# A change to a kernel

A Trainium2 kernel in raw Bass. Each change is traced through the code before it is run; then its result is given, and at the end why.

## The inputs

From the reference program:

~~~python
D_MODEL = 1024
BATCH = 1
SEQ = 512
DEPTH = 2
N_A_LAYERS = DEPTH // 2
N_B_LAYERS = DEPTH - N_A_LAYERS
D_FF = 4 * D_MODEL
NORM_EPS = 1e-6
CHUNK = 128
SGU_WIDTH = D_MODEL
SGU_GROUPS = 8
SGU_GROUP_DIM = SGU_WIDTH // SGU_GROUPS
N_HEADS = 16
N_KV_HEADS = 4
HEADS_PER_GROUP = N_HEADS // N_KV_HEADS
HEAD_DIM = D_MODEL // N_HEADS
CMP_BLOCK = 32
CMP_STRIDE = 16
CMP_HIDDEN = 4 * HEAD_DIM
SEL_BLOCK = 64
N_SELECT = 16
WINDOW = 512
Q_BLOCK = 16
N_BRANCH = 3
FORCE_SCORE = 1e4
DEPTH_2 = 1
D_MIX = D_MODEL
SB_HEADS = 8
SB_HEAD_DIM = 64
SB_WIDTH = SB_HEADS * SB_HEAD_DIM
DF_HEADS = 4
DF_HEAD_DIM = 64
DF_V_DIM = 2 * DF_HEAD_DIM
DF_QK_WIDTH = DF_HEADS * 2 * DF_HEAD_DIM
DF_WIDTH = DF_HEADS * DF_V_DIM
IN_COLS = 4 * SB_WIDTH + 2 * DF_QK_WIDTH + 2 * DF_WIDTH
BLOCK_Q = 128
EPS = 1e-6
_drawn_inputs = setup_inputs
def setup_inputs(seed=0):
    out = dict(first_inputs(seed))
    for name, value in second_inputs(seed + 1).items():
        if name != "x":
            out[name + "_2"] = value
    return out
def setup_inputs(seed=0):
    import zlib
    import numpy as np
    out = dict(_drawn_inputs(seed))
    spreads = {}
    factors = {'a_ln_b': 3.959,
     'cmp_b1': 6.476,
     'cmp_b2': 3.415,
     'norm_g_2': 8.0,
     'b_ada_2': 8.0,
     'q_norm_g_2': 8.0,
     'k_norm_g_2': 8.0,
     'lambda_q1_2': 4.761,
     'lambda_k1_2': 8.0,
     'lambda_q2_2': 64.0,
     'lambda_k2_2': 64.0,
     'subln_g_2': 36.606}
    for name, (base, spread) in spreads.items():
        noise = np.random.default_rng([zlib.crc32(name.encode()), seed]).standard_normal(out[name].shape)
        drawn = base * np.exp(spread * noise) if base else spread * noise
        out[name] = __import__('jax').numpy.asarray(drawn.astype(out[name].dtype))
    for name, factor in factors.items():
        out[name] = (out[name] * factor).astype(out[name].dtype)
    return out
~~~

## The kernel

This version passes the check below. Parts that the changes do not touch are left out, as marked.

~~~python
import math
import numpy as np
import concourse.bass as bass
from concourse import mybir
F32 = mybir.dt.float32
F32R = mybir.dt.float32r
BF16 = mybir.dt.bfloat16
ALU = mybir.AluOpType
ACT = mybir.ActivationFunctionType
AX_X = mybir.AxisListType.X
RADD = bass.bass_isa.ReduceOp.add
P = 128
T, D = 512, 1024
TT = T // P
KT = D // P
# ... lines 16 to 19 left out
FLOOR = -1e25
HEADS, GROUPS, HD = 16, 4, 64
CMP, CMP_STRIDE, CMP_BLOCK = 31, 16, 32
# ... lines 23 to 30 left out
        self.chunk = self.group = self.mod = self.gate = self.tile = 0
# ... lines 32 to 52 left out
def program(nc, x, c, ada_w, ada_b, norm_g, a_w_in, a_ln_g, a_ln_b, a_w_s, a_b_s, a_w_out, kv_ada_w,
# ... lines 54 to 63 left out
    X, _ = sb("X", [P, TT, D])
# ... lines 65 to 67 left out
    HIDh, o_hid = sb("HIDh", [P, KT, T], F32R)
    HIDl, o_hidl = sb("HIDl", [P, KT, T], F32R)
    RAW, o_raw = sb("RAW", [P, 4, 2048])
    WL = at("WL", [P, 4, 2048], F32R, o_raw)
    WH, o_w = sb("WH", [P, 4, 2048], F32R)
    MRAW, o_mraw = sb("MRAW", [P, 2, 4, 512])
    MACC, o_macc = sb("MACC", [P, 512])
    MROW, _ = sb("MROW", [P, 512])
    GB, _ = sb("GB", [P, 2, 512])
    GATE, o_gate = sb("GATE", [P, 3, D])
    RB, o_rb = sb("RB", [P, 2, 512])
    SQ, _ = sb("SQ", [P, 2, 512])
    IDENT, _ = sb("IDENT", [P, P])
    C1, _ = sb("C1", [P, PAR1])
    C02, _ = sb("C02", [P, P + PAR2])
    MCOL, _ = sb("MCOL", [P, P])
    AB, _ = sb("AB", [P, 2, 8])
    AB2, _ = sb("AB2", [P, 2, 8])
    SCT, _ = sb("SCT", [P, 2, 8])
    CS, _ = sb("CS", [P, 8])
    ST, _ = sb("ST", [P, 3, 8])
    EPST, _ = sb("EPST", [P, 1])
    GT, o_gt = sb("GT", [P, TT, GROUPS * 4 * 3])
    SM, _ = sb("SM", [P, 48])
    NS, _ = sb("NS", [P, 2, TT])
    ONES, _ = sb("ONES", [P, 1])
# ... lines 94 to 108 left out
    E2 = at("E2", [P, 2, KT, 256], F32, o_y)
    QT = at("QT", [P, KT, T], F32, o_y)
    GROW = at("GROW", [48, T], F32, o_rb + 4096)
    KDh = at("KDh", [P, 2, GROUPS, T], F32R, o_ht)
    KDl = at("KDl", [P, 2, GROUPS, T], F32R, o_ht + 16384)
    VT = at("VT", [P, 2, TT, GROUPS * HD], F32, o_macc)
    R = at("R", [P, 2, GROUPS, T // 2], F32, o_rb)
    CW1 = [at("CW1k", [P, 16, 256], F32, o_mraw), at("CW1v", [P, 16, 256], F32, o_hid)]
    RP = at("RP", [P, 2, 2, 8, GROUPS, CMP], F32, o_hid + 16384)
    w_at = [o_w]
    def scratch(name, shape, dt=F32):
        t = at(name, shape, dt, w_at[0])
        w_at[0] += -(-int(np.prod(shape[1:])) * 4 // 32) * 32
        assert w_at[0] <= o_w + 32768
# ... lines 123 to 139 stand in the diff
    SQT, SKT, SV, SG, DQ, DK, DG, DV = second
    SBH, SBL = at("SBH", [P, 4, T], F32R, o_hid), at("SBL", [P, 4, T], F32R, o_hid + 8192)
    DSQ = [at(f"DSQ{i}", [P, T], F32, o_mraw + 2048 * i if i < 7 else o_macc) for i in range(8)]
    LAM = at("LAM", [P, 4, HD], F32, o_macc)
    SLP = at("SLP", [P, 8], F32, o_gt)
    SP_ = [at(f"SP{e}", [P, 1280], F32, o_w + 16384 + 5120 * e) for e in range(2)]
    AZ = [at("AZ0", [P, 1280], F32, o_w + 26624), at("AZ1", [P, 1280], F32, o_gate + 7168)]
    SPH = [at(f"SPH{e}", [P, 1280], F32R, o_w + 16384 + 5120 * e) for e in range(2)]
    SPL = [at("SPL0", [P, 1280], F32R, o_w + 26624), at("SPL1", [P, 1280], F32R, o_gate + 7168)]
    LOWER, LOWER_L = (at(n, [P, 768], dt, o_macc + 2048) for n, dt in (("LOWER", F32), ("LOWER_L", F32R)))
    LOWER_H = at("LOWER_H", [P, 640], F32R, o_macc + 5120)
    TRI, NON = (at(n, [P, P], F32R, o_rb + 2048 + 512 * i) for i, n in enumerate(("TRI", "NON")))
    MS, IDS = (at(n, [P, P], BF16, o_rb + 3072 + 256 * i) for i, n in enumerate(("MS", "IDS")))
    BONE = at("BONE", [P, P], F32, o_rb + 3584)
    ZK = SQ
# ... lines 155 to 162 left out
    PS = nc.alloc_psum_tensor("PS", [P, 8, 512], F32)
    def sem(name):
        return nc.alloc_semaphore(name)
    par1_in, par_in, ws_in, ln_in, bs_in = (sem(n) for n in ("par1_in", "par_in", "ws_in", "ln_in", "bs_in"))
    x_in = [sem(f"x_in{tt}") for tt in range(TT)]
    pool_c, ones_c = sem("pool_consts"), sem("ones")
    w_in = [sem(f"w_in{s}") for s in range(4)]
    w_hi, w_lo, w_used = sem("w_hi"), sem("w_lo"), sem("w_used")
    m_in = [sem("m_in0"), sem("m_in1")]
    m3_in, w_first = [sem("m3_in0"), sem("m3_in1")], sem("w_first")
    m_acc, m_red, m_c, m_post, gb_in = (sem(n) for n in ("m_acc", "m_red", "m_c", "m_post", "gb_in"))
    full, ev_a, ev_d = sem("full"), sem("ev_a"), sem("ev_d")
    tile_hi, tile_rdy = sem("tile_hi"), sem("tile_rdy")
    cols, act_c, coef = sem("cols"), sem("act_c"), sem("coef")
    n_sq, n_sd, n_rs, n_y, n_x, n_xn, n_full = (sem(n) for n in (
        "n_sq", "n_sd", "n_rs", "n_y", "n_x", "n_xn", "n_full"))
    coef0, x_raw, x_ev = sem("first_coefs"), sem("x_raw"), sem("x_scaled")
    mix_t, mix_w, mix_b, mix_e, mix_cr = (sem("mix_" + n) for n in (
        "turned", "weights", "bias", "bias_moved", "bias_ready"))
    relu_rdy, relu_sq = sem("relu_rdy"), sem("relu_sq")
    n_s1, n_bi, n_g1, n_ev, n_e2, t2_hi, t2_rdy = (sem(n) for n in (
        "n_first_sum", "n_first_bias", "n_first_gated", "n_turned", "n_turned2", "tile2_hi", "tile2_rdy"))
    ln_st, ln_sd, ln_v, mix_c = sem("ln_st"), sem("ln_sd"), sem("ln_v"), sem("mix_c")
    cw0_in = sem("cw0_in")
# ... lines 187 to 195 stand in the diff
    z_r, z_a, z_pv, z_f, z_oh, z_ol = (sem("sb_" + n) for n in ("rem", "a", "pv", "gated", "out_hi", "out_lo"))
    lam_in, lam_c, dn_sq, dn_ss, dn_sd, dn_r, dn_n = (sem("df_" + n) for n in (
        "lam_in", "lam", "sq", "ss", "sd", "r", "n"))
    d_sl, d_sa, d_sb, d_sc, d_nm, d_ex, d_rc, d_nr, d_t, d_pt, d_pv, d_o = (sem("d_" + n) for n in (
        "slope", "staged_a", "staged_b", "scores", "negmax", "exp", "recip", "diff", "turned", "pt", "pv", "out"))
    d_sq, d_ss, d_sd, d_rs, d_on, d_ot, d_f = (sem("d_o_" + n) for n in (
        "sq", "ss", "sd", "rs", "on", "turned", "gated"))
    pool_passed, sync_passed = sem("pool_passed"), sem("sync_passed")
    out_rdy, out_done = sem("out_rdy"), sem("out_done")
    def cols_of(w, at_, n=512):
        return w.rearrange("(k p) n -> p k n", p=P)[:, :, bass.ds(at_, n)]
# ... lines 207 to 242 left out
        def mod(which, chunk, gate=None, meanwhile=(None, None)):
# ... lines 244 to 302 left out
        n.chunk = 2
# ... lines 304 to 373 left out
    def pool_program(pool):
# ... lines 375 to 382 left out
        pool.memset(IDENT[:], 0.0).then_inc(pool_c, 1)
        pool.memset(EPST[:], EPS).then_inc(pool_c, 1)
        pool.memset(ONES[:], 1.0).then_inc(ones_c, 1)
        pool.wait_ge(pool_c, 2)
        pool.affine_select(out=IDENT[:], in_=IDENT[:], compare_op=ALU.not_equal, fill=1.0, base=0,
                           pattern=[[-1, P]], channel_multiplier=1).then_inc(pool_c, 1)
        pool.wait_ge(ws_in, 16)
        pool.affine_select(out=WSR[:], in_=WSR[:], compare_op=ALU.is_ge, fill=0.0, base=0,
                           pattern=[[0, 8], [-1, P]], channel_multiplier=1).then_inc(pool_c, 1)
# ... lines 392 to 395 left out
        pool.tensor_tensor(flat(MIXC[:]), flat(MIXC[:]), flat(BS[:]), ALU.add).then_inc(mix_cr, 1)
        for _ in range(6):
            mod()
        for _ in range(18):
            mod()
        pool.wait_ge(full, 4 * group_of["compress"])
        pool.memset(MD[:], 0.0).then_inc(pool_c, 1)
# ... lines 403 to 413 stand in the diff
            s, q = slice(HD * e, HD * e + HD), 2 * (pair % 2) + e
            if e:
                pool.wait_ge(a_sh, 2 * pair + 1)
            pool.tensor_copy(QS[s, q, :], QT[s, pair, :]).then_inc(a_sh, 1)
            pool.wait_ge(a_sh, 2 * pair + e + 1)
        def stage_lo(pair, e):
            s, o, q = slice(HD * e, HD * e + HD), slice(HD * (1 - e), HD * (1 - e) + HD), 2 * (pair % 2) + e
            pool.wait_ge(a_sh, 2 * pair + 2)
# ... lines 422 to 452 stand in the diff
        pool.memset(TRI[:].bitcast(F32), -1.0).then_inc(pool_c, 1)
        pool.memset(NON[:].bitcast(F32), -1.0).then_inc(pool_c, 1)
        pool.memset(MS[:], 0.0).then_inc(pool_c, 1)
        pool.memset(IDS[:], 0.0).then_inc(pool_c, 1)
        pool.wait_ge(pool_c, 15)
        pool.affine_select(out=TRI[:], in_=TRI[:].bitcast(F32), compare_op=ALU.is_ge, fill=0.0, base=0,
                           pattern=[[-1, P]], channel_multiplier=1).then_inc(pool_c, 1)
        pool.affine_select(out=MS[:], in_=MS[:], compare_op=ALU.is_ge, fill=NEG, base=-1,
                           pattern=[[1, P]], channel_multiplier=-1).then_inc(pool_c, 1)
        pool.affine_select(out=IDS[:], in_=IDS[:], compare_op=ALU.not_equal, fill=1.0, base=0,
                           pattern=[[-1, P]], channel_multiplier=1).then_inc(pool_c, 1)
        pool.iota(MBF[:], pattern=[[1, 512]], base=-384, channel_multiplier=-1,
                  allow_small_or_imprecise_dtypes=True).then_inc(pool_c, 1)
        for h in range(DF_HEADS):
            pool.memset(SLP[:, h:h + 1], 2.0 ** (-8.0 * (h + 1) / DF_HEADS)).then_inc(pool_c, 1)
        pool.wait_ge(pool_c, 23)
        pool.affine_select(out=MBF[:], in_=MBF[:], compare_op=ALU.is_ge, fill=NEG, base=384,
                           pattern=[[-1, 512]], channel_multiplier=1).then_inc(pool_c, 1)
        pool.wait_ge(pool_c, 24)
        pool.tensor_copy(MB[:], MBF[:]).then_inc(pool_c, 1)
        pool.memset(BONE[:], 0.0).then_inc(pool_c, 1)
        pool.wait_ge(pool_c, 26)
# ... lines 475 to 488 left out
        def stage_df(half, head):
            staged = (d_sa, d_sb)[half]
            for e in range(2):
                s, c_ = slice(HD * e, HD * e + HD), slice(256 * half, 256 * half + 256)
                pool.tensor_copy(FQ[s, e, c_], DQ[s, head, c_]).then_inc(staged, 1)
                pool.wait_ge(staged, 3 * head + 1 + e)
            pool.tensor_scalar(SID[:, half, :], IDENT[:], SLP[:, head:head + 1], None, ALU.mult
                               ).then_inc(staged, 1)
            pool.wait_ge(staged, 3 * head + 3)
        pool.wait_ge(z_r, 3 * SB_HEADS)
        pool.memset(FQ[:], 0.0).then_inc(pool_c, 1)
        pool.wait_ge(pool_c, 29)
        pool.wait_ge(dn_n, 1)
        stage_df(0, 0)
        stage_df(1, 0)
        pool.wait_ge(dn_n, 4)
        for h in range(1, DF_HEADS):
# ... lines 506 to 521 stand in the diff
        return [("P", 0), ("P", 1), ("N", 0), ("P", 2), ("N", 1), ("P", 3), ("N", 2), ("N", 3)] if post \
            else [("N", tt) for tt in range(TT)]
    def act_program(act):
        n = Count()
        jobs, firsts, xs, norms = [0], [0], [0], [0]
        def width(u):
            return 4 * 48 if u // 2 == GATE_CHUNK else 2048
        def hi(u):
            act.wait_ge(w_in[u % 4], 16 * (u // 4 + 1))
            act.activation(WH[:, wslot(u), 0:width(u)], RAW[:, u % 4, 0:width(u)], ACT.Copy).then_inc(w_hi, 1)
        def split_next():
            hi(2 * n.chunk + 2)
            hi(2 * n.chunk + 3)
        def chunk(evict, split=True):
            if split:
                split_next()
            for b in range(4):
                if evict is not None:
# ... lines 540 to 549 left out
        def scaled(k, src, done):
            if k >= 2:
                act.wait_ge(tile_rdy, k - 1)
            act.activation(RB[:, k % 2, :], src, ACT.Identity, scale=AB[:, 0, k:k + 1],
                           bias=AB[:, 1, k:k + 1]).then_inc(done, 1)
        def head():
            for tt in range(TT):
                act.wait_ge(x_in[tt], 16)
                if tt >= 1:
                    act.wait_ge(n_sd, tt)
                squares(X[:, tt, :], ST[:, 0, tt:tt + 1], n_sq)
                act.wait_ge(n_sq, tt + 1)
                root(tt, ST[:, 0, tt:tt + 1], EPST[:])
            hi(0)
            act.wait_ge(coef0, 1)
            for k in range(4):
                act.wait_ge(full, 4 + k + 1)
                scaled(k, PS[:, k, :], ev_a)
            hi(2)
            for k in range(4):
                act.wait_ge(full, 8 + k + 1)
                act.activation(XR[:, k, :], PS[:, k, :], ACT.Copy).then_inc(x_raw, 1)
            act.wait_ge(mix_t, 2)
            for i in range(2):
                act.activation(WST[:, 4 * i:4 * i + 4, :].rearrange("p g t -> p (g t)"), PS[:, i, :], ACT.Copy
                               ).then_inc(mix_w, 1)
            hi(1)
            act.wait_ge(mix_b, 1)
            for i in range(2):
                act.activation(MIXC[:, 4 * i:4 * i + 4, :].rearrange("p g t -> p (g t)"), PS[:, 2 + i, :], ACT.Copy
                               ).then_inc(mix_e, 1)
            act.wait_ge(coef0, 2)
            act.wait_ge(x_raw, 4)
            for k in range(4, KT):
                scaled(k, XR[:, k - 4, :], x_ev)
            act.wait_ge(m_acc, 32)
            hi(3)
            n.group = 3
            n.tile = 8
        def norm(from_psum, second=False):
# ... lines 590 to 626 left out
            def turned(h, k):
# ... lines 628 to 632 left out
                act.activation(RQ[:, i % 4, :], ps, ACT.Identity, scale=AB[:, 0, k:k + 1],
                               bias=AB[:, 1, k:k + 1]).then_inc(n_ev, 1)
# ... lines 635 to 674 left out
        act.activation(ST[:, 1, 0:TT], SM[:, 0:2 * TT].rearrange("p (t m) -> p t m", m=2)[:, :, 1], ACT.Sqrt,
                       scale=1.0, bias=EPST[:]).then_inc(ln_sd, 1)
# ... lines 677 to 716 left out
        def queries(b, ps):
            if b == 0:
                act.wait_ge(t2_rdy, 16)
            act.activation(QT[:, b, :], ps, ACT.Copy, scale=0.125).then_inc(ev_a, 1)
# ... lines 721 to 735 left out
        def kv_br(br):
            def evict(b, ps):
# ... lines 738 to 743 left out
                else:
                    t0 = 2 * (b - 2)
                    act.activation(VT[:, br, t0:t0 + 2, :].rearrange("p t d -> p (t d)"), ps, ACT.Copy
# ... lines 747 to 750 left out
        chunk(kv_br(1), split=False)
        for j in range(2):
# ... lines 753 to 755 left out
            for mo in range(2):
                act.activation(HC[:, mo, :], PS[:, 2 * j + mo, 0:GROUPS * CMP], ACT.Gelu_apprx_tanh,
                               bias=C1[:, C_B1 + 2 * j + mo:C_B1 + 2 * j + mo + 1]).then_inc(hc_r, 1)
            if j == 0:
                act.wait_ge(kc_f, 1)
                act.wait_ge(pool_c, 8)
                act.activation(KCF[:, :, 0:CMP], PS[:, 4, 0:GROUPS * CMP].rearrange("p (g c) -> p g c", c=CMP),
# ... lines 763 to 806 stand in the diff
        chunk(to(lambda b: SQT[:, b, :], scale=0.125))
        chunk(to(lambda b: SKT[:, b, :]))
        def hi_two(u):
            if u % 2 == 0:
                act.wait_ge(w_used, u // 2)
            else:
                act.wait_ge(full, 4 * CHUNK_GROUP[(u - 3) // 2] + 4)
            hi(u)
# ... lines 815 to 817 left out
        def sb_exp(h, part):
            f, t, _ = SB_PART[part]
            act.wait_ge(z_az, 2 * h + part + 1)
            act.activation(AZ[h % 2][:, f:t], AZ[h % 2][:, f:t], ACT.Exp).then_inc(z_e, 1)
        def sb_log(h, part):
            f, t, _ = SB_PART[part]
            act.wait_ge(z_e, 2 * h + part + 1)
            act.activation(AZ[h % 2][:, f:t], AZ[h % 2][:, f:t], ACT.Ln, bias=1.0).then_inc(z_l, 1)
# ... lines 826 to 891 left out
        n.group, n.chunk = 67, OUT_CHUNK
        act.wait_ge(z_pv, SB_HEADS)
        def df_exps(n_):
            for u in (2 * n_, 2 * n_ + 1):
                d = u % 6
                L = P * (n_ % TT + 1)
# ... lines 898 to 900 left out
                act.activation(DB[d][:, 0:L], PS[:, u % 4, 0:L], ACT.Exp, bias=SM[:, u % 4:u % 4 + 1],
                               accum_out=SM[:, 4 + u % 4:5 + u % 4]).then_inc(d_ex, 1)
        def df_copy(n_):
            L = P * (n_ % TT + 1)
# ... lines 905 to 925 left out
        chunk(None, split=False)
# ... lines 927 to 935 left out
    def dve_program(dve):
# ... lines 937 to 940 left out
        def lo(u, at_=None):
# ... lines 942 to 991 left out
        def chunk(evict, mods=(), split=True, posted=False):
# ... lines 993 to 1075 left out
        def norm(row, sets, from_psum, mods=()):
# ... lines 1077 to 1231 left out
        def mixer_out(row, sets, mods=()):
# ... lines 1233 to 1286 left out
        chunk(None, split=False)
# ... lines 1288 to 1296 left out
        def kv_br(br):
            def evict(b, ps):
                i = 2 * br + b
                if b < 2:
                    dve.wait_ge(k_hi, i + 1)
                    for e in range(2):
                        s, h = slice(HD * e, HD * e + HD), 2 * b + e
                        dve.tensor_tensor(KDl[s, br, h, :], ps[s, :], KDh[s, br, h, :].bitcast(F32),
                                          ALU.subtract).then_inc(k_lo, 1)
# ... lines 1306 to 1312 left out
        chunk(kv_br(1), split=False)
# ... lines 1314 to 1316 left out
        for j in range(2):
            for half in range(2):
                for h in range(GROUPS):
                    pos = C02[:, P + Q_POS + 16 * j + 8 * half:P + Q_POS + 16 * j + 8 * half + 8]
                    dve.tensor_tensor(RP[:, j, half, :, h, :],
                                      R[:, j, h, :].rearrange("p (c m) -> p m c", m=8)[:, :, half:half + CMP],
                                      pos[:, :, None].to_broadcast([P, 8, CMP]), ALU.add).then_inc(rp_c, 1)
        dve.wait_ge(kc_full32, 1)
        dve.tensor_copy(KCh[:], KCF[:]).then_inc(kc_r, 1)
        dve.wait_ge(kc_r, 1)
# ... lines 1327 to 1388 stand in the diff
        lo(2 * n.chunk + 1)
        mixer_out(G_L1[0], [(48 + 32, 48 + 24, C_NG + 48, AB)])
        ff(1, [(B_2 + 8, B_2, C_NG2, AB)])
        chunk(None)
        chunk(None)
        lo(2 * SG_CHUNK)
        lo(2 * SG_CHUNK + 1)
        dve.tensor_scalar(SM[:, 40:41], C02[:, P + Q_QG:P + Q_QG + 1], 0.125, None, ALU.mult).then_inc(lam_c, 1)
        dve.wait_ge(lam_in, 64)
        dve.tensor_tensor(LAM[:, 0:2, :], LAM[:, 0:2, :], LAM[:, 2:4, :], ALU.mult).then_inc(lam_c, 1)
        dve.wait_ge(lam_c, 2)
        dve.tensor_reduce(SM[:, 32:34], LAM[:, 0:2, :], AX_X, ALU.add).then_inc(lam_c, 1)
        def minus_abs(h, part):
            f, t, c_ = SB_PART[part]
            e, at_ = h % 2, 2 * h + part + 1
            z = PSF[:, 1536 * e + c_:1536 * e + c_ + t - f]
            dve.wait_ge(z_z, at_)
            dve.tensor_scalar(SP_[e][:, f:t], z, 0.0, None, ALU.max).then_inc(z_rl, 1)
            dve.wait_ge(z_rl, at_)
            dve.scalar_tensor_tensor(out=AZ[e][:, f:t], in0=SP_[e][:, f:t], scalar=-2.0, in1=z,
                                     op0=ALU.mult, op1=ALU.add).then_inc(z_az, 1)
# ... lines 1410 to 1495 left out
        n.group, n.chunk = 67, OUT_CHUNK
        def negmaxes(n_):
            for u in (2 * n_, 2 * n_ + 1):
                dve.wait_ge(d_sc, u + 1)
                dve.tensor_reduce(SM[:, u % 4:u % 4 + 1], PS[:, u % 4, 0:P * (n_ % TT + 1)], AX_X, ALU.max,
                                  negate=True).then_inc(d_nm, 1)
        def difference(n_):
            L, a, r = P * (n_ % TT + 1), 4 + 2 * (n_ % 2), 8 + 2 * (n_ % 4)
# ... lines 1504 to 1561 left out
        chunk(add_out(1), split=False)
    def pe_program(pe):
# ... lines 1564 to 1581 left out
        def three(po, k, s, kind, th, tl, u, c_=slice(0, 512)):
# ... lines 1583 to 1593 left out
        def chunk(kind, th, tl, width=512, mixed=False, early=None, between=None, by_depth=False):
# ... lines 1595 to 1792 left out
        for c_ in range(2):
# ... lines 1794 to 1804 left out
        n.group, n.chunk, n.tile = 5, 2, 8
# ... lines 1806 to 1839 left out
        for j in range(2):
            pe.wait_ge(*((cw0_in, 16) if j == 0 else (cw_in, 80)))
            for mo in range(2):
                for m in range(16):
# ... lines 1844 to 1847 left out
                    mm = pe.matmul(PS[:, 2 * j + mo, 0:GROUPS * CMP], CW1[j][:, m, P * mo:P * mo + P], rhs,
# ... lines 1849 to 1851 left out
            if j == 0:
                pe.wait_ge(cw_in, 80)
                for mo in range(2):
                    mm = pe.matmul(PS[:, 4, 0:GROUPS * CMP], W2K[:, mo].rearrange("p a d -> p (a d)"), HC[:, mo, :],
                                   start=(mo == 0), stop=(mo == 1))
            else:
                for h in range(GROUPS):
                    for mo in range(2):
                        mm = pe.matmul(PS[0:CMP, 5, HD * h:HD * h + HD], HC[:, mo, CMP * h:CMP * h + CMP],
                                       W2V[:, mo, :], start=(mo == 0), stop=(mo == 1))
            mm.then_inc(kc_f, 1)
        pe.wait_ge(kc_r, 3)
        pe.wait_ge(pool_c, 11)
# ... lines 1865 to 1929 stand in the diff
        tail_and_next(HIDh, HIDl, "A")
        ff("A")
        chunk("A", HTh, HTl)
        chunk("B", HTh, HTl)
        def product(kind, b, where):
            for k in range(KT):
# ... lines 1936 to 1938 left out
                mm = three(PS[:, where, :], k, slice(P * b, P * b + P), kind, HTh, HTl, u)
# ... lines 1940 to 1945 left out
        def make_z(h):
# ... lines 1947 to 1949 left out
            for k in (3, 0, 2, 1):
                st, b, c_ = 3 - k, 3 * e + SB_BANK[k], SB_COL[k]
                if k % 2:
                    keys, queries = SKT[own, j, P * st:P * st + P], SQT[own, j, P * st:T]
                else:
                    keys, queries = ZK[other, 0, P * st:P * st + P], ZK[other, 1, P * st:T]
                pe.matmul(PS[:, b, c_:c_ + T - P * st], keys, queries, start=(k != 2), stop=False,
                          skip_group_check=True)
            masked = PS[:, 3 * e, 0:2 * P].rearrange("p (a b) -> p a b", a=2)
            pe.matmul(masked, IDS[:], MS[:, None, :].to_broadcast([P, 2, P]), start=False, stop=False,
                      skip_group_check=True)
# ... lines 1961 to 1963 left out
        def minus_sums(h):
            e = h % 2
            hi, lo = SPH[e], SPL[e]
            def add(m, b, c_, n_, src, at_):
                return pe.matmul(PS[:, 3 * e + b, c_:c_ + n_], m[:], src[:, at_:at_ + n_], start=False, stop=True,
                                 skip_group_check=True)
# ... lines 1970 to 1986 left out
        def sb_values(h):
# ... lines 1988 to 1990 left out
            for i, ks in ((2, (0, 2, 1)), (3, (3,))):
                pe.wait_ge(z_a, 3 * h + i)
                for k in ks:
                    st = 3 - k
                    mm = pe.matmul(PS[HD * e:HD * e + HD, 6, P * st:T], SV[:, st, HD * h:HD * h + HD],
                                   AZ[e][:, SB_AT[k]:SB_AT[k] + P * (k + 1)], start=(k == 0), stop=(k == 3),
                                   skip_group_check=True)
# ... lines 1998 to 2027 left out
        def df_scores(n_):
            h, i = n_ // TT, n_ % TT
            L = P * (i + 1)
# ... lines 2031 to 2033 left out
            for e in range(2):
                out_ = PS[:, (2 * n_ + e) % 4, 0:L]
                pe.matmul(out_, FQ[:, e, P * i:P * i + P], DK[:, h, 0:L], start=True, stop=False,
                          skip_group_check=True)
                pe.matmul(out_, SID[:, i // 2, :], MB[:, 384 - P * i:512], start=False, stop=True,
                          skip_group_check=True).then_inc(d_sc, 1)
# ... lines 2040 to 2114 left out
~~~

## The check

Each version is built for the chip and then run in the instruction-level simulator with its race detector on. The run must end, and the outputs must be finite and agree with the reference within bounds. A version can fail by a data race, a semaphore race, a deadlock, NaN or inf, wrong values, a read of memory that it has not written, or a refusal by the build. The simulator fills memory that was never written with NaN and refuses most reads of bytes that still belong to an earlier tile. The race detector takes semaphore waits and drains, with what follows from them, as order. Queue order serves between TensorE's matmuls and transposes, except in the row-tile case below; on another engine it does not order a compute instruction's write after an earlier compute instruction's read, whatever the distance. It also counts as data races, when nothing orders them, two engines on one PSUM bank and 32-partition quadrant, reads included; two matmuls from different row tiles of one tiling mode into one bank and quadrant; and two Pool instructions in which different Q7 cores both read or both write the same 16 partitions, the cores being counted from each operand's start partition. A wait on an engine's compute instruction covers its earlier compute instructions. Most reads of SBUF or PSUM bytes last written under another tensor's name are refused, padding included.

## Change 1, to the kernel above

~~~diff
--- before.py
+++ after.py
@@ -123,17 +123,19 @@
         return t
     QS = scratch("QS", [P, 4, T], F32R)
     PB = [at(f"PB{i}", [P, 512], F32, o_rb + 2048 * i if i < 4 else o_mraw + 2048 * (i - 4)) for i in range(12)]
-    PT = [scratch(f"PT{i}", [P, 512]) for i in range(4)]
-    MD, IDB = scratch("MD", [P, P], BF16), scratch("IDB", [P, P], BF16)
-    MCM = scratch("MCM", [P, TT, CMP], BF16)
-    KCF, VC = scratch("KCF", [P, GROUPS, 32]), scratch("VC", [CMP, GROUPS, HD])
-    KCh, KCl = scratch("KCh", [P, GROUPS, 32], F32R), scratch("KCl", [P, GROUPS, 32], F32R)
-    HC = scratch("HC", [P, 2, GROUPS * CMP])
+    KCF, HC = scratch("KCF", [P, GROUPS, 32]), scratch("HC", [P, 2, GROUPS * CMP])
     W2K, W2V = scratch("W2K", [P, 2, 2, HD]), scratch("W2V", [P, 2, HD])
     B2V = scratch("B2V", [CMP, HD])
-    assert w_at[0] <= o_w + 24576
-    w_at[0] = o_w + 24576
-    PT += [scratch(f"PT{i}", [P, 512]) for i in range(4, 8)]
+    KC = scratch("KC", [P, GROUPS, 2, 32], F32R)
+    KCh, KCl = KC[:, :, 0, :], KC[:, :, 1, :]
+    VC = scratch("VC", [P, GROUPS, 2 * HD])
+    assert w_at[0] <= o_w + 16384
+    w_at[0] = o_w + 16384
+    PT = [scratch(f"PT{i}", [P, 512]) for i in range(5)]
+    PBC = [scratch(f"PBC{i}", [P, P]) for i in range(2)]
+    PTC = [scratch(f"PTC{i}", [P, 2 * P]) for i in range(2)]
+    MD, IDB = scratch("MD", [P, P], BF16), scratch("IDB", [P, P], BF16)
+    MCM = scratch("MCM", [P, TT, 32], BF16)
     second = [at(n, [P, 4, T], F32, o) for n, o in (
         ("SQT", o_hid), ("SKT", o_hid + 8192), ("SV", o_hid + 16384), ("SG", o_hid + 24576),
         ("DQ", o_y), ("DK", o_y + 8192), ("DG", o_mraw), ("DV", o_mraw + 8192))]
@@ -187,9 +189,11 @@
     cw_in, rp_c, hc_f, hc_r, kc_f, kc_r = (sem(n) for n in (
         "cw_in", "rp_c", "hc_full", "hc_rdy", "kc_full", "kc_rdy"))
     k_hi, k_lo, kc_full32 = sem("k_hi"), sem("k_lo"), sem("kc_full32")
-    a_sh, a_st, a_sc, a_mx, a_nm, a_ex, a_rc, a_ps, a_t, a_pta, a_ptd, a_pv, a_oh, a_ol = (sem("nsa_" + n) for n in (
-        "staged_hi", "staged", "scores", "max", "negmax", "exp", "coef", "weights", "turned", "pt_act", "pt_dve", "pv",
-        "out_hi", "out_lo"))
+    vc_zero, vc_copies = sem("nsa_cmp_values_cleared"), sem("nsa_cmp_values_copied")
+    a_sh, a_st, a_sc, a_mx, a_nm, a_ex, a_cs, a_rc = (sem("nsa_" + n) for n in (
+        "staged_hi", "staged", "scores", "max", "negmax", "exp", "cmp_sums", "coef"))
+    a_pc, a_pd, a_ps, a_t, a_pta, a_ptd, a_pv, a_oh, a_ol = (sem("nsa_" + n) for n in (
+        "cmp_weights", "weights_dve", "weights_pool", "turned", "pt_act", "pt_dve", "pv", "out_hi", "out_lo"))
     z_sk, z_z, z_rl, z_az, z_e, z_l, z_sp, z_sh, z_sl, z_c, z_ch, z_cl = (sem("sb_" + n) for n in (
         "keys_staged", "z", "relu", "abs", "e", "log", "softplus", "softplus_hi", "softplus_lo", "lower", "lower_hi",
         "lower_lo"))
@@ -403,11 +407,14 @@
         pool.memset(MCM[:], 0.0).then_inc(pool_c, 1)
         pool.memset(IDB[:], 0.0).then_inc(pool_c, 1)
         pool.memset(KCF[:], 0.0).then_inc(pool_c, 1)
+        pool.memset(VC[:], 0.0).then_inc(vc_zero, 1)
+        for i in range(2):
+            pool.memset(PTC[i][:], 0.0).then_inc(vc_zero, 1)
         pool.wait_ge(pool_c, 8)
         pool.affine_select(out=MD[:], in_=MD[:], compare_op=ALU.is_ge, fill=NEG, base=0,
                            pattern=[[-1, P]], channel_multiplier=1).then_inc(pool_c, 1)
         pool.affine_select(out=MCM[:], in_=MCM[:], compare_op=ALU.is_ge, fill=NEG, base=-(CMP_BLOCK - 1),
-                           pattern=[[P, TT], [-CMP_STRIDE, CMP]], channel_multiplier=1).then_inc(pool_c, 1)
+                           pattern=[[P, TT], [-CMP_STRIDE, 32]], channel_multiplier=1).then_inc(pool_c, 1)
         pool.affine_select(out=IDB[:], in_=IDB[:], compare_op=ALU.not_equal, fill=1.0, base=0,
                            pattern=[[-1, P]], channel_multiplier=1).then_inc(pool_c, 1)
         def stage_hi(pair, e):
@@ -422,31 +429,33 @@
             pool.tensor_tensor(QS[o, q, :], QT[s, pair, :], QS[s, q, :].bitcast(F32), ALU.subtract).then_inc(a_st, 1)
             pool.wait_ge(a_st, 2 * pair + e + 1)
         def weights(u):
-            b, pair, qt, br, e, L = unit(u)
-            c_ = 24 + 6 * (b % 2)
-            pool.wait_ge(a_rc, 3 * b + 3)
-            pool.wait_ge(a_ex, u + 1)
-            if br == 0:
-                two = PB[u % 12][:, 0:64].rearrange("p (e c) -> p e c", e=2)[:, :, 0:CMP]
-                pool.tensor_tensor(two, two, SM[:, c_:c_ + 2, None].to_broadcast([P, 2, CMP]), ALU.mult
-                                   ).then_inc(a_ps, 1)
-            else:
-                pool.tensor_scalar(PB[u % 12][:, 0:L], PB[u % 12][:, 0:L], SM[:, c_ + 2 * br + e:c_ + 2 * br + e + 1],
-                                   None, ALU.mult).then_inc(a_ps, 1)
-            pool.wait_ge(a_ps, u + 1)
+            S, i, pair, qts, blk, br, e, L = unit(u)
+            if i == 1:
+                pool.wait_ge(a_rc, 3 * S + 3)
+            for at_, br_ in parts(u):
+                w, c_ = PB[row(u) % 12][:, at_:at_ + L], 12 + 12 * (S % 2) + 6 * blk + 3 * e + 1 + br_
+                pool.tensor_scalar(w, w, SM[:, c_:c_ + 1], None, ALU.mult).then_inc(a_ps, 1)
+            pool.wait_ge(*scaled(u))
         pool.wait_ge(ev_a, freed(33)[0])
         pool.wait_ge(pool_c, 11)
         for pair in range(2):
             for stage in (stage_hi, stage_lo):
                 for e in range(2):
                     stage(pair, e)
-        for u in range(UNITS):
-            weights(u)
-            pair, step = (u + 27) // 20, (u + 27) % 20
-            if 2 <= pair < KT and step in (0, 2, 4, 6):
-                if step == 0:
-                    pool.wait_ge(a_sc, 20 * pair - 20)
-                (stage_hi, stage_lo)[step // 4](pair, step // 2 % 2)
+        pool.wait_ge(kc_r, 3)
+        pool.tensor_copy(VC[32:64, :, HD:2 * HD], VC[0:32, :, 0:HD]).then_inc(vc_copies, 1)
+        for S in range(SUPER):
+            pair = (S + 3) // 2
+            staged = S % 2 == 1 and pair < KT
+            if staged:
+                pool.wait_ge(a_sc, 2 * PER * (pair - 1))
+                for e in range(2):
+                    stage_hi(pair, e)
+            for i in (1, 2, 4, 5):
+                weights(PER * S + i)
+            if staged:
+                for e in range(2):
+                    stage_lo(pair, e)
         for _ in range(6):
             mod()
         pool.wait_ge(full, 4 * 60)
@@ -506,16 +515,47 @@
             for half in range(2):
                 pool.wait_ge(d_sc, 8 * h - 4 + 4 * half)
                 stage_df(half, h)
-    BLOCKS = 4 * KT
-    UNITS = 5 * BLOCKS
-    TURN_LAG, COPY_LAG, VALUES_LAG = 10, 11, 16
+    SUPER, PER = 2 * KT, 7
+    UNITS = PER * SUPER
+    TURN_LAG, COPY_LAG, VALUES_LAG = 12, 14, 16
     def unit(u):
-        b, k = u // 5, u % 5
-        return b, b // TT, b % TT, (k + 1) // 2, (k - 1) % 2, (P * (b % TT + 1) if k else CMP)
+        S, i = u // PER, u % PER
+        qts = (S % 2, 3 - S % 2)
+        if i == 0:
+            return S, i, S // 2, qts, None, None, None, 32
+        if i in (2, 5):
+            return S, i, S // 2, qts, 0, None, i // 5, P * (qts[0] + 1)
+        return S, i, S // 2, qts, 1, i // 4, i // 3 - i // 4, P * (qts[1] + 1)
+    def parts(u):
+        S, i, pair, qts, blk, br, e, L = unit(u)
+        return ((0, 0), (L, 1)) if br is None else ((0, br),)
+    def wide(u):
+        S, i, pair, qts, blk, br, e, L = unit(u)
+        return 2 * P if i == 0 else L if blk else 2 * L
+    def row(u):
+        return 6 * (u // PER) + u % PER - 1
+    def weights_of(u):
+        return PB[row(u) % 12] if u % PER else PBC[u // PER % 2]
+    def turned_of(u):
+        return PT[row(u) % 5] if u % PER else PTC[u // PER % 2]
+    def scaled(u):
+        S, i = u // PER, u % PER
+        if i == 0:
+            return a_pc, S + 1
+        if i in (3, 6):
+            return a_pd, 2 * S + i // 3
+        return a_ps, 6 * S + (0, 1, 3, 0, 4, 6)[i]
     def by_act(u):
-        return u % 5 in (0, 2, 4)
+        return u % PER in (0, 1, 2, 4)
     def copied(u):
         return (a_pta if by_act(u) else a_ptd), sum(by_act(v) == by_act(u) for v in range(u + 1))
+    def summed(u):
+        return 3 * (u // PER) + (1, 2, 2, 2, 3, 3, 3)[u % PER]
+    def before_in_pt(u):
+        if u % PER == 0:
+            return u - 2 * PER
+        r = row(u) - 5
+        return PER * (r // 6) + r % 6 + 1 if r >= 0 else -1
     SB_BANK, SB_COL, SB_AT = (0, 1, 0, 2), (0, 0, P, 0), (0, 512, P, 768)
     SB_PART = ((0, 768, 0), (768, 1280, 1024))
     def jobs(post):
@@ -763,44 +803,47 @@
                                ACT.Identity,
                                bias=C02[:, P + Q_B2:P + Q_B2 + 1]).then_inc(kc_full32, 1)
         def exp(u):
-            b, pair, qt, br, e, L = unit(u)
+            S, i, pair, qts, blk, br, e, L = unit(u)
             act.wait_ge(a_nm, u + 1)
-            if u >= 12:
-                act.wait_ge(a_t, u - 11)
-            if u % 5 == 0 and b >= 2:
-                act.wait_ge(a_rc, 3 * (b - 1))
-            sums = 12 + 6 * (b % 2)
-            for e in (range(2) if br == 0 else (e,)):
-                o = 32 * e if br == 0 else 0
-                c_ = 2 * (u % 4) + (e if br == 0 else 0)
-                a = act.activation(PB[u % 12][:, o:o + L], PS[:, u % 4, o:o + L], ACT.Exp,
-                                   bias=SM[:, c_:c_ + 1],
-                                   accum_out=SM[:, sums + 2 * br + e:sums + 2 * br + e + 1])
+            if i == 0:
+                act.activation(PBC[S % 2][:], PBC[S % 2][:], ACT.Exp, scale=-1.0).then_inc(a_ex, 1)
+                return
+            if S >= 2:
+                act.wait_ge(a_t, u - 2 * PER + 1)
+            sums, w = 12 + 12 * (S % 2) + 6 * blk + 3 * e + 1, weights_of(u)
+            for j, (at_, br_) in enumerate(parts(u)):
+                c_ = 2 * (u % 4) + j
+                a = act.activation(w[:, at_:at_ + L], PS[:, u % 3, at_:at_ + L], ACT.Exp, bias=SM[:, c_:c_ + 1],
+                                   accum_out=SM[:, sums + br_:sums + br_ + 1])
             a.then_inc(a_ex, 1)
         def copy(u):
-            b, pair, qt, br, e, L = unit(u)
             act.wait_ge(a_t, u + 1)
-            if u >= 8:
-                act.wait_ge(a_pv, (u - 8) // 5 + 1)
-            p, w = (CMP, 2 * P) if br == 0 else (P, L)
-            act.activation(PT[u % 8][0:p, 0:w], PS[0:p, 4 + u % 2, 0:w], ACT.Copy).then_inc(a_pta, 1)
-        def out_hi(b):
-            qt = b % TT
-            act.wait_ge(a_pv, b + 1)
-            act.activation(HIDh[:, b // TT, P * qt:P * qt + P], PS[:, 6 + b % 2, 0:P], ACT.Copy).then_inc(a_oh, 1)
-        for t in range(UNITS + VALUES_LAG + 2):
+            if before_in_pt(u) >= 0:
+                act.wait_ge(a_pv, summed(before_in_pt(u)))
+            p = P if u % PER else HD
+            act.activation(turned_of(u)[0:p, 0:wide(u)], PS[0:p, 3 + u % 3, 0:wide(u)], ACT.Copy).then_inc(a_pta, 1)
+        def both(t, S):
+            a, b = unit(PER * S)[3]
+            return t[:, S // 2, :].rearrange("p (t c) -> p t c", c=P)[:, a:b + 1:b - a, :]
+        def out_hi(S):
+            act.wait_ge(a_pv, 3 * S + 3)
+            act.activation(both(HIDh, S), PS[:, 6 + S % 2, 0:2 * P].rearrange("p (t c) -> p t c", c=P), ACT.Copy
+                           ).then_inc(a_oh, 1)
+        act.wait_ge(vc_zero, 3)
+        for t in range(UNITS + VALUES_LAG + 1):
+            if 0 <= t - COPY_LAG < UNITS and by_act(t - COPY_LAG):
+                copy(t - COPY_LAG)
             if t < UNITS:
                 exp(t)
-            if 0 <= t - COPY_LAG < UNITS and by_act(t - COPY_LAG):
-                copy(t - COPY_LAG)
-            b, at_ = (t - VALUES_LAG - 1) // 5, (t - VALUES_LAG - 1) % 5
-            if at_ == 0 and 0 <= b < BLOCKS:
-                out_hi(b)
-            if t == UNITS + 2:
+            S, at_ = (t - VALUES_LAG - PER) // PER, (t - VALUES_LAG) % PER
+            if at_ == 0 and 0 <= S < SUPER:
+                out_hi(S)
+            if t == UNITS + 6:
                 act.wait_ge(a_sc, UNITS)
                 hi(2 * n.chunk)
-        act.wait_ge(a_pv, BLOCKS)
-        hi(2 * n.chunk + 1)
+            if t == UNITS + COPY_LAG:
+                act.wait_ge(a_pv, 3 * SUPER - 2)
+                hi(2 * n.chunk + 1)
         n.tile += 8
         mixer_out()
         ff(False)
@@ -1327,62 +1370,91 @@
         dve.tensor_tensor(KCl[:], KCF[:], KCh[:].bitcast(F32), ALU.subtract).then_inc(kc_r, 1)
         dve.wait_ge(kc_f, 2)
         dve.wait_ge(cw_in, 80)
-        dve.tensor_tensor(VC[:], PS[0:CMP, 5, 0:GROUPS * HD].rearrange("p (g d) -> p g d", g=GROUPS),
+        dve.wait_ge(vc_zero, 3)
+        dve.tensor_tensor(VC[0:CMP, :, 0:HD], PS[0:CMP, 5, 0:GROUPS * HD].rearrange("p (g d) -> p g d", g=GROUPS),
                           B2V[:, None, :].to_broadcast([CMP, GROUPS, HD]), ALU.add).then_inc(kc_r, 1)
+        def four(t):
+            return t.rearrange("p (r c) -> p r c", r=4)
         def negmax(u):
-            b, pair, qt, br, e, L = unit(u)
+            S, i, pair, qts, blk, br, e, L = unit(u)
+            dve.wait_ge(a_sc, u + 1)
+            if i == 0:
+                if S >= 2:
+                    dve.wait_ge(a_t, u - 2 * PER + 1)
+                two = PS[:, u % 3, 0:2 * P].rearrange("p (r k c) -> p r k c", r=4, k=2)
+                w = four(PBC[S % 2][:])
+                dve.tensor_reduce(w, two.rearrange("p r k c -> p r c k"), AX_X, ALU.add).then_inc(a_mx, 1)
+                dve.wait_ge(a_mx, 2 * S + 1)
+                dve.tensor_reduce(SM[:, 8:12], w, AX_X, ALU.max).then_inc(a_mx, 1)
+                dve.wait_ge(a_mx, 2 * S + 2)
+                dve.scalar_tensor_tensor(out=w, in0=SM[:, 8:12, None].to_broadcast([P, 4, 32]), scalar=FLOOR, in1=w,
+                                         op0=ALU.max, op1=ALU.subtract).then_inc(a_nm, 1)
+                return
             c_ = 2 * (u % 4)
-            dve.wait_ge(a_sc, u + 1)
-            if br == 0:
-                m = SM[:, 8 + 2 * (b % 2):10 + 2 * (b % 2)]
-                v = PS[:, u % 4, 0:64].rearrange("p (e c) -> p e c", e=2)[:, :, 0:CMP]
-                dve.tensor_reduce(m, v, AX_X, ALU.max).then_inc(a_mx, 1)
-                dve.wait_ge(a_mx, b + 1)
-                dve.tensor_scalar(SM[:, c_:c_ + 2], m, FLOOR, -1.0, ALU.max, ALU.mult).then_inc(a_nm, 1)
+            if br is None:
+                m, v = SM[:, c_:c_ + 2], PS[:, u % 3, 0:2 * L].rearrange("p (h c) -> p h c", h=2)
             else:
-                dve.tensor_reduce(SM[:, c_:c_ + 1], PS[:, u % 4, 0:L], AX_X, ALU.max, negate=True
-                                  ).then_inc(a_nm, 1)
+                m, v = SM[:, c_:c_ + 1], PS[:, u % 3, 0:L]
+            dve.tensor_reduce(m, v, AX_X, ALU.max, negate=True).then_inc(a_nm, 1)
         def copy(u):
-            b, pair, qt, br, e, L = unit(u)
             dve.wait_ge(a_t, u + 1)
-            if u >= 8:
-                dve.wait_ge(a_pv, (u - 8) // 5 + 1)
-            dve.tensor_copy(PT[u % 8][:, 0:L], PS[:, 4 + u % 2, 0:L]).then_inc(a_ptd, 1)
-        def coefs_of(b, i):
-            o, c_ = 12 + 6 * (b % 2), 24 + 6 * (b % 2)
+            if before_in_pt(u) >= 0:
+                dve.wait_ge(a_pv, summed(before_in_pt(u)))
+            dve.tensor_copy(turned_of(u)[:, 0:wide(u)], PS[:, 3 + u % 3, 0:wide(u)]).then_inc(a_ptd, 1)
+        def sums_of(S):
+            return SM[:, 12 + 12 * (S % 2):24 + 12 * (S % 2)]
+        def cmp_col(S):
+            return sums_of(S).rearrange("p (r b) -> p r b", b=3)[:, :, 0:1]
+        def cmp_sums(S):
+            dve.wait_ge(a_ex, PER * S + 1)
+            dve.tensor_reduce(cmp_col(S), four(PBC[S % 2][:]), AX_X, ALU.add).then_inc(a_cs, 1)
+        def coefs_of(S):
+            s_, (a, b), head = sums_of(S), unit(PER * S)[3], 2 * (S // 2)
+            dve.wait_ge(a_ex, PER * S + PER)
+            dve.wait_ge(a_cs, S + 1)
+            dve.tensor_scalar(s_, s_, 1e-30, None, ALU.max).then_inc(a_rc, 1)
+            dve.wait_ge(a_rc, 3 * S + 1)
+            dve.reciprocal(s_, s_).then_inc(a_rc, 1)
+            dve.wait_ge(a_rc, 3 * S + 2)
+            s_ = s_.rearrange("p (t c) -> p t c", t=2)
+            dve.tensor_tensor(s_, GT[:, a:b + 1:b - a, 3 * head:3 * head + 6], s_, ALU.mult).then_inc(a_rc, 1)
+        def weights(u):
+            S, i, pair, qts, blk, br, e, L = unit(u)
             if i == 0:
-                dve.wait_ge(a_ex, 5 * b + 5)
-                dve.tensor_scalar(SM[:, o:o + 6], SM[:, o:o + 6], 1e-30, None, ALU.max).then_inc(a_rc, 1)
+                dve.wait_ge(a_rc, 3 * S + 3)
+                dve.tensor_tensor(four(PBC[S % 2][:]), four(PBC[S % 2][:]), cmp_col(S).to_broadcast([P, 4, 32]),
+                                  ALU.mult).then_inc(a_pc, 1)
                 return
-            dve.wait_ge(a_rc, 3 * b + i)
-            if i == 1:
-                if b >= 2:
-                    dve.wait_ge(a_ps, 5 * (b - 1))
-                dve.reciprocal(SM[:, c_:c_ + 6], SM[:, o:o + 6]).then_inc(a_rc, 1)
-            else:
-                head = 4 * (b // 8) + 2 * (b // TT % 2)
-                gates_ = GT[:, b % TT, 3 * head:3 * head + 6].rearrange("p (i b) -> p b i", b=3)
-                r = SM[:, c_:c_ + 6].rearrange("p (b i) -> p b i", b=3)
-                dve.tensor_tensor(r, gates_, r, ALU.mult).then_inc(a_rc, 1)
-        def out_lo(b):
-            out_ = (slice(None), b // TT, slice(P * (b % TT), P * (b % TT) + P))
-            dve.wait_ge(a_oh, b + 1)
-            dve.tensor_tensor(HIDl[out_], PS[:, 6 + b % 2, 0:P], HIDh[out_].bitcast(F32), ALU.subtract
-                              ).then_inc(a_ol, 1)
-        for t in range(UNITS + VALUES_LAG + 3):
-            b, at_ = (t - 6) // 5, (t - 6) % 5
-            if at_ < 3 and 0 <= b < BLOCKS:
-                coefs_of(b, at_)
+            w, c_ = weights_of(u)[:, 0:L], 6 * blk + 3 * e + 1 + br
+            dve.tensor_scalar(w, w, sums_of(S)[:, c_:c_ + 1], None, ALU.mult).then_inc(a_pd, 1)
+        def both(t, S):
+            a, b = unit(PER * S)[3]
+            return t[:, S // 2, :].rearrange("p (t c) -> p t c", c=P)[:, a:b + 1:b - a, :]
+        def out_lo(S):
+            dve.wait_ge(a_oh, S + 1)
+            dve.tensor_tensor(both(HIDl, S), PS[:, 6 + S % 2, 0:2 * P].rearrange("p (t c) -> p t c", c=P),
+                              both(HIDh, S).bitcast(F32), ALU.subtract).then_inc(a_ol, 1)
+        for t in range(UNITS + VALUES_LAG + 2):
             if 0 <= t - COPY_LAG < UNITS and not by_act(t - COPY_LAG):
                 copy(t - COPY_LAG)
             if t < UNITS:
                 negmax(t)
-            b, at_ = (t - VALUES_LAG - 2) // 5, (t - VALUES_LAG - 2) % 5
-            if at_ == 0 and 0 <= b < BLOCKS:
-                out_lo(b)
-            if t == UNITS + 5:
+            S = (t - 2) // PER
+            if (t - 2) % PER == 0 and S < SUPER:
+                cmp_sums(S)
+            S, at_ = (t - 8) // PER, (t - 8) % PER
+            if 0 <= S < SUPER:
+                if at_ == 0:
+                    coefs_of(S)
+                    weights(PER * S)
+                elif at_ in (1, 4):
+                    weights(PER * S + 3 * (at_ // 4 + 1))
+            S = (t - VALUES_LAG - PER - 1) // PER
+            if (t - VALUES_LAG - 1) % PER == 0 and 0 <= S < SUPER:
+                out_lo(S)
+            if t == UNITS + 7:
                 lo(2 * n.chunk)
-        dve.wait_ge(a_ol, BLOCKS)
+        dve.wait_ge(a_ol, SUPER)
         for _ in range(8):
             dve.sem_inc(tile_rdy, 1)
         n.tile += 8
@@ -1865,65 +1937,70 @@
         pe.wait_ge(ev_a, freed(37)[0])
         pe.wait_ge(ev_d, freed(37)[1])
         def scores(u):
-            b, pair, qt, br, e, L = unit(u)
-            s, g = u % 4, pair // 2
-            if u % 20 == 0:
+            S, i, pair, qts, blk, br, e, L = unit(u)
+            g = pair // 2
+            if u % (2 * PER) == 0:
                 pe.wait_ge(a_st, 2 * pair + 2)
-            if u >= 4:
-                pe.wait_ge(a_ex, u - 3)
-            for e in (range(2) if br == 0 else (e,)):
-                q = QS[:, 2 * (pair % 2) + e, P * qt:P * qt + P]
-                if br == 0:
-                    kh, kl = KCh[:, g, :], KCl[:, g, :]
-                    out_ = PS[:, s, 32 * e:32 * e + 32]
-                    where, mask = PS[:, s, 32 * e:32 * e + CMP], MCM[:, qt, :]
+            if u >= 3:
+                pe.wait_ge(a_ex, u - 2)
+            def queries(qt, h):
+                return QS[:, 2 * (pair % 2) + h, P * qt:P * qt + P]
+            if i == 0:
+                for r in range(4):
+                    pe.matmul(PS[:, u % 3, HD * r:HD * r + HD], queries(qts[r // 2], r % 2),
+                              KC[:, g].rearrange("p k c -> p (k c)"), start=(r == 0), stop=False, skip_group_check=True)
+                where = PS[:, u % 3, 0:2 * P].rearrange("p (t h c) -> p t h c", t=2, h=2)[:, :, :, 0:32]
+                mask = MCM[:, qts[0]:qts[1] + 1:qts[1] - qts[0], None, :].to_broadcast([P, 2, 2, 32])
+            else:
+                if br is None:
+                    out_, of = PS[:, u % 3, 0:2 * L].rearrange("p (b c) -> p b c", b=2), slice(0, 2)
+                    where, mask = out_[:, :, L - P:L], MD[:, None, :].to_broadcast([P, 2, P])
                 else:
-                    kh, kl = KDh[:, br - 1, g, 0:L], KDl[:, br - 1, g, 0:L]
-                    out_ = PS[:, s, 0:L]
-                    where, mask = PS[:, s, P * qt:P * qt + P], MD[:]
-                pe.matmul(out_, q, kh, start=True, stop=False, skip_group_check=True)
-                pe.matmul(out_, q, kl, start=False, stop=False, skip_group_check=True)
-                mm = pe.matmul(where, IDB[:], mask, start=False, stop=True, skip_group_check=True)
-            mm.then_inc(a_sc, 1)
+                    out_, of = PS[:, u % 3, 0:L], br
+                    where, mask = out_[:, L - P:L], MD[:]
+                for k in (KDh, KDl):
+                    pe.matmul(out_, queries(qts[blk], e), k[:, of, g, 0:L], start=(k is KDh), stop=False,
+                              skip_group_check=True)
+            pe.matmul(where, IDB[:], mask, start=False, stop=True, skip_group_check=True).then_inc(a_sc, 1)
         def turn(u):
-            b, pair, qt, br, e, L = unit(u)
-            pe.wait_ge(a_ps, u + 1)
-            if u >= 2:
-                pe.wait_ge(*copied(u - 2))
-            if br == 0:
-                for e in range(2):
-                    mm = pe.transpose(PS[0:CMP, 4 + u % 2, P * e:P * e + P], PB[u % 12][:, 32 * e:32 * e + CMP],
-                                      IDENT[:])
+            pe.wait_ge(*scaled(u))
+            if u >= 3:
+                pe.wait_ge(*copied(u - 3))
+            step, rows_ = (P, P) if u % PER else (HD, HD)
+            for i in range(wide(u) // P):
+                mm = pe.transpose(PS[0:rows_, 3 + u % 3, P * i:P * i + P], weights_of(u)[:, step * i:step * i + step],
+                                  IDENT[:])
+            mm.then_inc(a_t, 1)
+        def values(u):
+            S, i, pair, qts, blk, br, e, L = unit(u)
+            g = pair // 2
+            def head(b, h):
+                return PS[HD * h:HD * h + HD, 6 + S % 2, P * b:P * b + P]
+            if i == 0:
+                pe.wait_ge(*copied(u))
+                if S >= 2:
+                    pe.wait_ge(a_ol, S - 1)
+                mm = pe.matmul(PS[:, 6 + S % 2, 0:2 * P], VC[:, g, :], PTC[S % 2][:], start=True, stop=False,
+                               skip_group_check=True)
             else:
-                for kt in range(qt + 1):
-                    mm = pe.transpose(PS[:, 4 + u % 2, P * kt:P * kt + P], PB[u % 12][:, P * kt:P * kt + P], IDENT[:])
-            mm.then_inc(a_t, 1)
-        def values(b):
-            qt, g = b % TT, b // TT // 2
-            if b >= 2:
-                pe.wait_ge(a_ol, b - 1)
-            pe.wait_ge(*copied(5 * b + 3))
-            pe.wait_ge(*copied(5 * b + 4))
-            def head(e):
-                return PS[HD * e:HD * e + HD, 6 + b % 2, 0:P]
-            for e in range(2):
-                pe.matmul(head(e), VC[:, g, :], PT[5 * b % 8][0:CMP, P * e:P * e + P], start=True, stop=False,
-                          skip_group_check=True)
-            for br in range(2):
-                for kt in range(qt + 1):
-                    for e in range(2):
-                        mm = pe.matmul(head(e), VT[:, br, kt, HD * g:HD * g + HD],
-                                       PT[(5 * b + 1 + 2 * br + e) % 8][:, P * kt:P * kt + P], start=False,
-                                       stop=(br == 1 and kt == qt), skip_group_check=True)
+                for v in (u - 2, u - 1, u):
+                    pe.wait_ge(*copied(v))
+                for v in (u - 2, u, u - 1):
+                    S, i, pair, qts, blk, br, e, L = unit(v)
+                    for at_, br_ in parts(v):
+                        for kt in range(qts[blk] + 1):
+                            c_ = at_ + P * kt
+                            mm = pe.matmul(head(blk, e), VT[:, br_, kt, HD * g:HD * g + HD], turned_of(v)[:, c_:c_ + P],
+                                           start=False, stop=(br_ == 1 and kt == qts[blk]), skip_group_check=True)
             mm.then_inc(a_pv, 1)
-        for t in range(UNITS + VALUES_LAG + 1):
+        pe.wait_ge(vc_copies, 1)
+        for t in range(UNITS + VALUES_LAG):
+            if t < UNITS:
+                scores(t)
+            if 0 <= t - VALUES_LAG < UNITS and (t - VALUES_LAG) % PER in (0, 3, 6):
+                values(t - VALUES_LAG)
             if 0 <= t - TURN_LAG < UNITS:
                 turn(t - TURN_LAG)
-            if t < UNITS:
-                scores(t)
-            b, at_ = (t - VALUES_LAG) // 5, (t - VALUES_LAG) % 5
-            if at_ == 0 and 0 <= b < BLOCKS:
-                values(b)
         n.tile += 8
         tiles()
         chunk("B", HIDh, HIDl)
~~~

### Trace

1. Hunks in order.
 - Layout: KCF, HC, W2K, W2V, B2V, KC and VC follow QS. PT (5), PBC (2), PTC (2), MD, IDB and MCM start at o_w+16384.
 - Semaphores: vc_zero, vc_copies, a_cs, a_pc, a_pd are added.
 - Pool: three new memsets, MCM 32 wide, new `weights`, a copy inside VC, a new staging loop.
 - Helpers: SUPER=16, PER=7, UNITS=112, lags 12/14/16.
 - ACT: exp, copy, out_hi, and when two weight halves are split.
 - DVE: cmp max/sum, coefs in SM 12:36, some weights, out_lo.
 - PE: scores in banks 0-2, turns in 3-5, values in 6-7.

2. Space. QS 8192, KCF 512, HC 992, W2K 1024, W2V 512, B2V 256, KC 1024, VC 2048: 14560, under 16384. From 16384: PT 10240 gives 26624, PBC 1024 gives 27648, PTC 2048 gives 29696, MD and IDB 512 each, MCM 512 (counted at 4 bytes): 31232, under 32768. Both asserts hold.

3. Do early writers meet live weights in WH? MD, IDB, MCM, PTC now lie in the fourth 8192-byte slot, W2K and friends in the second. The memsets follow `pool.wait_ge(full, 4 * group_of["compress"])`; the W2K loads and their waits, and `wslot`, are left out. MD was already in WH memory behind that same full count. The printed lines name no live reader, so this remains a residual risk.

4. Units. S even has qts (0,3), S odd (1,2). i=1: blk1 br0 e0; i=2: blk0 e0 both branches; i=3: blk1 br0 e1; i=4: blk1 br1 e0; i=5: blk0 e1 both; i=6: blk1 br1 e1. All eight combinations appear once. Widths are 2L ≤ 512 for blk0 and L ≤ 512 for blk1, so each fits one bank.

5. Compressed scores. Four matmuls write 64 columns each, `start=(r == 0)`. The first clears the bank's bits, and the others find clear bits and overwrite, as the PSUM page of the Trainium skill describes. The mask adds onto columns 0:32 of each 64. DVE sums the hi and lo halves. Key column 31 comes from KCF's memset; its mask test is at most 511-496-31 = -16, so it is always masked. `max(m, FLOOR) - w`, then Exp with scale -1, gives exp(w-m); a fully masked row gives zeros, and the `1e-30` clamp keeps the reciprocal finite.

6. VC contents. Could a padded row be NaN? `pool.memset(VC[:], 0.0)` covers all rows; DVE writes 0:31 after `vc_zero` 3; Pool copies rows 0:32 to 32:64, other columns, after `kc_r` 3. PTC rows 64 up are zero and copies fill 0:64. Transposing 64 columns of PBC puts head 0 in rows 0-31 and head 1 in 32-63, matching VC's block form. All 128 rows are finite.

7. That copy shifts partitions, so different Q7 cores write 32:64 than in neighbouring Pool instructions. Before it, the memset is ordered through vc_zero, DVE and kc_r, and stage_lo ends in an a_st wait. After it, `weights(1)` waits a_rc 3, which follows a_ex, a_sc and PE's `pe.wait_ge(vc_copies, 1)`. Ordered both ways.

8. Counts for scaled. Pool takes i=1,2,4,5 with 1,2,1,2 increments: 1,3,4,6, the table's values. DVE does 3 and 6: a_pd 2S+1, 2S+2. a_pc is S+1. Pool's single a_rc wait at i=1 suffices, because coefs_of waited `a_ex, PER*S+PER`.

9. SM columns. Negmax uses 0:8 by u%4; negmax(u+4) waits a_sc u+5, whose scores waited a_ex u+2, so exp(u) has read its column. The cmp max uses 8:12; its next write waits a later a_mx increment, covering the earlier read. Sums are 6blk+3e+1+br, cmp at +0; r=2blk+e matches PBC's order, and GT columns 3*head..+6 with head=2*pair match. Reuse at S+2: exp(u) waits turn(u-14), which waited the weights that read that very column. The cmp column is reused after a_ex of 7(S+2), behind negmax's wait on that turn.

10. PB rows are reused after 12 rows, that is u-14: `act.wait_ge(a_t, u - 2 * PER + 1)` closes it. For PBC the wait is on DVE before the first reduce. In-place steps on DVE wait a_mx, a_cs, a_rc in turn.

11. PT rotation over five. u=6 (row 5) waits row 0 = u1, a_pv 2. u=10 (row 8) waits row 3 = u4, a_pv 3. Values(3) runs at PE t=19, copy(6) at DVE t=20; values(6) at t=22, copy(10) at t=24. In general, for i=1..6 the needed values come at 7S+12, +12, +15, +15, +15, +19 against copies at 7S+15 to +20. No cycle. First uses return -1 and skip the wait.

12. Other cycles. scores(t) needs exp(t-3); turn(7S) at 7S+12 needs a_pc from DVE step 7S+8; turn(7S+6) at 7S+18 needs DVE step 7S+12. Pool at S=1 waits a_sc 14, reached at PE t=13, where turn(1) needs only S=0 weights. scores(28) needs a_st 6, staged after S=1's weights; PE then has turned only to u=15. values(7S) needs a_ol S-1, out_lo at 7S+10 against 7S+16. It flows.

13. Banks. Bank u%3 is rewritten after exp(u-3), which follows its DVE read; 3+u%3 after copied(u-3); 6+S%2 after out_lo(S-2), itself after out_hi. Compress banks 0-5: `kc_r` 3 and freed(37) precede scores. The value matmuls all use K=128, so no two row tiles meet; `start=True` covers all 128 rows and 256 columns before the `start=False` ones.

14. Last trips. out_hi(15) at t=128, ACT range 129; out_lo at 129, range 130; values(111) at 127, range 128. The early split at t=126 waits a_pv 46, values(105), VC's last read; QS and KC were freed by a_sc 112. That fits WH's second slot; the mapping is unseen, but the first split, released by a_sc alone both before and now, fits QS's slot. Later splits follow out_hi(15)'s a_pv 48.

15. Legality. The mask's [P,2,2,32] broadcast, the 4-D reduce input and the [P,4,1] reduce output fit ordinary access patterns. `KCh[:]` on a view stays element aligned. Pool touches no PSUM.

16. Weighing: no failing line found. The riskiest new access is PE's whole-row read of VC and PTC, closed by the `vc_zero` and `vc_copies` waits. The unseen slot timing in step 3 is the remaining doubt. A pass is expected.

Verdict before the run: it passes the check (chance of passing: 77 in 100).

### Result

The version passed the check. It also gave the right result on a Trainium2 chip.

## Why change 1 passed

A near version failed with a data race:

~~~text
RaceCondition: Serialization hazard (Pool instruction with Q7 core 4 writing SBUF partitions 64-79 then Pool instruction with Q7 core 0 writing SBUF partitions 64-79): the earlier instruction is Pool instruction #41 and engine Pool is only synchronized with Pool instructions through #36 when the current instruction issues; two Q7 cores both reading, or both writing, the same 16 SBUF partitions at the same time can corrupt data and hang the Pool engine (seen on trn2 hardware). Make the Pool engine wait for the earlier instruction's completion before it issues the current one.
Earlier instruction:
[cut]
~~~

From that version to this one:

~~~diff
--- before.py
+++ after.py
@@ -410,5 +410,5 @@
         pool.memset(VC[:], 0.0).then_inc(vc_zero, 1)
         for i in range(2):
-            pool.memset(PTC[i][HD:P, :], 0.0).then_inc(vc_zero, 1)
+            pool.memset(PTC[i][:], 0.0).then_inc(vc_zero, 1)
         pool.wait_ge(pool_c, 8)
         pool.affine_select(out=MD[:], in_=MD[:], compare_op=ALU.is_ge, fill=NEG, base=0,
@@ -830,4 +830,5 @@
             act.activation(both(HIDh, S), PS[:, 6 + S % 2, 0:2 * P].rearrange("p (t c) -> p t c", c=P), ACT.Copy
                            ).then_inc(a_oh, 1)
+        act.wait_ge(vc_zero, 3)
         for t in range(UNITS + VALUES_LAG + 1):
             if 0 <= t - COPY_LAG < UNITS and by_act(t - COPY_LAG):
~~~

The weakest place is the run of Pool memsets that ends with `pool.memset(VC[:], 0.0)` and the two PTC memsets, with no wait between them. The message gives the deciding rule: two Q7 cores writing the same 16 partitions in Pool instructions that no wait separates are a hazard, whichever bytes they touch. Cores are counted from the operand's start partition. The Trainium skill's GPSIMD page agrees that consecutive Pool instructions are not a barrier between cores.

In the near version `PTC[i][HD:P, :]` starts at partition 64, so core 0 writes 64-79. The full-height memset before it, likely VC's as instruction #41, has core 4 there. Pool was synchronized only through #36.

The passing `pool.memset(PTC[i][:], 0.0)` starts at partition 0, like its neighbours, so core 4 writes 64-79 every time. The next `affine_select` instructions also start at 0. `pool.wait_ge(pool_c, 8)` does not count the PTC memsets; the equal starts protect this place.

Clearing all rows now overlaps ACT's copies into PTC rows 0:64. `act.wait_ge(vc_zero, 3)` puts the three memsets before them. The wider memset without that wait is not run. The partition-shifting `tensor_copy` into `VC[32:64, ...]` has waits on both sides.

The trace in hindsight. The forecast was right. Step 7 came nearest: it applied the core rule to the VC copy and closed it correctly. It did not ask the same of the three new memsets, where the near version failed. Steps 6 and 16 relied on `vc_zero` for finite reads. Step 6 named the copies that fill PTC rows 0:64, but neither step asked whether those copies come after the memset, the order that ACT's wait gives. Steps 3 and 14 rested on the left-out `wslot` and W2K loads, and step 5's zeros on the left-out NEG. The pass settles these for this check, and the chip run gave the right result.

To carry over. When a change adds a Pool instruction among others with no wait between them, compare the operands' start partitions, even if they touch different buffers. If a memset is widened to match them, check that it is ordered before other engines' writes to the added rows.
